# A change to a kernel

A Trainium2 kernel in Tile. Each change is traced through the code before it is run; then its result is given, and at the end why.

## The inputs

From the reference program:

~~~python
D_MODEL = 1024
BATCH = 1
SEQ = 256
DEPTH = 1
D_RNN = 1024
RNN_BLOCKS = 16
RNN_BW = D_RNN // RNN_BLOCKS
CONV_W = 4
LRU_C = 8.0
N_HEADS = 16
N_KV = 4
HEAD_DIM = 64
GROUP = N_HEADS // N_KV
WINDOW = 128
BLOCK_Q = 128
Q_DIM = N_HEADS * HEAD_DIM
KV_DIM = N_KV * HEAD_DIM
N_EXPERTS = 32
TOP_K = 4
D_FF = 1024
SWIGLU_LIMIT = 7.0
SWIGLU_ALPHA = 1.702
MOE_BLOCK = 128
EPS = 1e-6
SPLITS = (D_RNN, D_RNN, Q_DIM, KV_DIM, KV_DIM, D_MODEL, D_MODEL)
D_IN = sum(SPLITS)
DEPTH_2 = 2
GRID_W = 64
CTX_LEN = 256
CONV_CH = 512
CONV_WIDTH = 31
N_HEADS_2 = 8
V_DIM = 2 * HEAD_DIM
QK_W = N_HEADS_2 * 2 * HEAD_DIM
ATTN_W = N_HEADS_2 * V_DIM
Q_BLOCK = 128
ROPE_BASE = 10000.0
POOL_CH = 512
POOL_WINDOWS = (2, 4, 8, 16)
POOL_GROUP = POOL_CH // len(POOL_WINDOWS)
N_BRANCH = 3
D_FF_2 = -(-(8 * D_MODEL) // (3 * 256)) * 256
N_MOD = 6
COL_A = 0
COL_Q = COL_A + 2 * CONV_CH
COL_K = COL_Q + QK_W
COL_V = COL_K + QK_W
COL_P = COL_V + ATTN_W
COL_G = COL_P + POOL_CH
def setup_inputs(seed=0):
    out = dict(first_inputs(seed))
    for name, value in second_inputs(seed + 1).items():
        if name != "x":
            out[name + "_2"] = value
    return out
def setup_inputs(seed=0):
    import zlib
    import numpy as np
    out = dict(_drawn_inputs(seed))
    spreads = {}
    factors = {'norm_post_ffn': 3.899,
     'rg_b_a': 8.0,
     'rg_b_x': 8.0,
     'attn_sinks': 4.13,
     'router_b': 3.161,
     'moe_b1': 7.95,
     'moe_b2': 8.0,
     'g_pre_mix_2': 6.784,
     'g_post_mix_2': 7.201,
     'b_gate_2': 8.0,
     'conv_b_2': 8.0,
     'conv_ln_g_2': 8.0,
     'conv_ln_b_2': 8.0,
     'lam_q1_2': 8.0,
     'lam_k1_2': 8.0,
     'lam_q2_2': 4.056,
     'lam_k2_2': 4.667,
     'subln_g_2': 8.0,
     'g_pre_ffn_2': 5.383,
     'g_post_ffn_2': 7.511}
    for name, (base, spread) in spreads.items():
        noise = np.random.default_rng([zlib.crc32(name.encode()), seed]).standard_normal(out[name].shape)
        drawn = base * np.exp(spread * noise) if base else spread * noise
        out[name] = __import__('jax').numpy.asarray(drawn.astype(out[name].dtype))
    for name, factor in factors.items():
        out[name] = (out[name] * factor).astype(out[name].dtype)
    return out
~~~

## The kernel

This version passes the check below. Parts that the changes do not touch are left out, as marked.

~~~python
import math
from contextlib import ExitStack
import numpy as np
import concourse.bass as bass
import concourse.tile as tile
from concourse import mybir
F32 = mybir.dt.float32
F32R = mybir.dt.float32r
BF16 = mybir.dt.bfloat16
I32 = mybir.dt.int32
U32 = mybir.dt.uint32
AF = mybir.ActivationFunctionType
OP = mybir.AluOpType
AX = mybir.AxisListType
# ... lines 15 to 29 stand in the diff
    c = 2048 // kt
    return w.reshape(kt, 128, n // c, c // 128, 128).transpose(2, 1, 3, 0, 4).reshape(n // c, 128, 2048)
def _tm(w):
    k, n = w.shape
# ... lines 34 to 37 left out
def _consts():
    ident = np.eye(128, dtype=np.float32)
    t = np.arange(128)
    lower = (t[:, None] < t[None, :]).astype(np.float32)
    iota = np.broadcast_to(np.arange(128, dtype=np.float32), (128, 128))
    dist = (t[:, None] + 128 - np.arange(256)[None, :]).astype(np.float32)
    dist = np.where((dist >= 0) & (dist < 128), dist, np.float32(NEG)).astype(np.float32)
    dist = np.concatenate([dist, dist[:, 128:]], axis=1)
    rot = np.zeros((128, 128), np.float32)
    for m in range(128):
        if m % 32 < 16:
            rot[m + 16, m] = -1.0
        else:
            rot[m - 16, m] = 1.0
    inv = np.float32(10000.0) ** (-np.arange(0, 32, 2, dtype=np.float32) / np.float32(32))
    tok = np.arange(256)
    ang = np.zeros((64, 256), np.float32)
    for r in range(64):
        base = (tok // 64 if r < 32 else tok % 64).astype(np.float32)
        ang[r] = base * inv[r % 16]
    ang = np.concatenate([ang, ang], axis=0)
    cinv = []
    for w in WINS:
        lo = np.clip(tok - w // 2, 0, 256)
# ... lines 62 to 68 stand in the diff
        off[k] = (o, o + v.shape[1])
        o += v.shape[1]
    return np.ascontiguousarray(np.concatenate(list(parts.values()), axis=1).astype(np.float32)), off
_CST, _COFF = _consts()
def _layout(inputs):
    f = {k: np.asarray(v) for k, v in inputs.items()}
    cols, cw = {}, []
    n = 0
    def add(name, v):
        nonlocal n
        v = v.reshape(-1, 128).T
        cols[name] = (n, n + v.shape[1])
# ... lines 81 to 126 left out
        return np.repeat(b.reshape(3, 4, 1, 512), 32, axis=2).reshape(3, 128, 512)
# ... lines 128 to 144 left out
    w1 = f["moe_w1"][0].reshape(NE, 4, 2, 128, 2, 512, 2).transpose(0, 4, 1, 3, 2, 6, 5)
# ... lines 146 to 152 left out
    out["w_y2"] = np.stack([np.concatenate([_fm(f["w_attn_out_2"][l]), _fm(f["w_conv_out_2"][l]), _fm(f["w_pool_out_2"][l])])
                            for l in range(2)])
    out["wpg"] = f["w_pool_group_2"].transpose(0, 2, 1, 3).reshape(2, 128, 512)
    out["w_out2"] = np.stack([_tm(f["w_out_2"][l]) for l in range(2)])
    w = f["w_ffn_in_2"]
    out["w_f1"] = np.stack([_fm(w[l]) for l in range(2)])
    w = f["w_ffn_out_2"]
    out["w_f2a"] = np.stack([np.concatenate([_tm(w[l][0:1024]), _tm(w[l][1024:2048])]) for l in range(2)])
    out["w_f2b"] = np.stack([_tm(w[l][2048:2816]) for l in range(2)])
    return {k: np.ascontiguousarray(v) for k, v in out.items()}, cols, rows
def drain(gen):
    for _ in gen:
# ... lines 165 to 172 stand in the diff
                acc = 0.0
                break
class _Path:
# ... lines 176 to 187 stand in the diff
    def __init__(self, tc, ctx, A, cols, rows, dbg=None):
        self.tc, self.nc, self.A = tc, tc.nc, A
        self.V, self.S, self.G, self.T = tc.nc.vector, tc.nc.scalar, tc.nc.gpsimd, tc.nc.tensor
        self.coff, self.roff = cols, rows
        self.dbg = dbg
        self.px = _Path(self, ["a"], ["b"], "left")
        self.pc = _Path(self, ["c"], ["c"], "right")
        self.cp = ctx.enter_context(self.px.pool("const"))
        self.rawp = ctx.enter_context(self.px.pool("raw", RAW))
        self.hlp = ctx.enter_context(self.px.pool("hl", 4))
        self.dp = ctx.enter_context(tc.tile_pool(name="dram", bufs=1, space=bass.MemoryType.DRAM))
        self.pp = ctx.enter_context(tc.tile_pool(name="ps", bufs=1, space=PSUM))
        nc = self.nc
        ncol = A["cols"].shape[1]
        self.cols = self.cp.tile([128, ncol], F32, name="cols")
        nc.sync.dma_start(self.cols, A["cols"])
        self.pw = self.cp.tile([128, 1], F32, name="pw")
        self.V.memset(self.pw, -0.5)
        self.eps = self.cp.tile([128, 1], F32, name="eps")
# ... lines 207 to 212 stand in the diff
        t = pool.tile([128, b - a], F32, name="c_" + n)
        (eng or self.nc.sync).dma_start(t, self.A["cst"][:, a:b])
        return t
    def col(self, n, i=None):
        a, b = self.coff[n]
        return self.cols[:, a:b] if i is None else self.cols[:, a + i:a + i + 1]
    def row(self, pool, n):
        a, b = self.roff[n]
        t = pool.tile([128, b - a], F32, name="r_" + n)
        self.nc.sync.dma_start(t, self.A["rows"][:, a:b].to_broadcast([128, b - a]))
        return t
    def bank(self, tag):
# ... lines 225 to 231 stand in the diff
        return t
    def split(self, src, n=1024):
        h = self.hlp.tile([128, 1024], F32R, name="wh", tag="wh")
        l = self.hlp.tile([128, 1024], F32R, name="wl", tag="wl")
        self.S.activation(h[:, :n], src, AF.Copy)
        self.nsplit += 1
        e = self.G if self.pool_every and self.nsplit % self.pool_every == 0 else self.V
# ... lines 239 to 245 stand in the diff
            wh, wl = self.split(raw[:, half * 1024:(half + 1) * 1024])
            for ft in range(nf):
# ... lines 248 to 251 left out
                for k in range(kt):
                    w = slice((ft * kt + k) * 128, (ft * kt + k) * 128 + 128)
                    ah, al = act(k)
                    self.T.matmul(o, wh[:, w], ah, start=(k == 0), stop=False)
                    self.T.matmul(o, wh[:, w], al, start=False, stop=False)
# ... lines 257 to 264 stand in the diff
            hv.append(self.split(raw[:, k0 * 256:(k0 + n) * 256], n * 256))
        ps = p.psd().rearrange("p (a n) -> p a n", a=2)
        for t in range(2):
            for k in range(kt):
                wh, wl = hv[k // 4]
                w = slice((k % 4) * 256, (k % 4) * 256 + 256)
                ah, al = act(k)
                ah, al = ah[:, t * 128:(t + 1) * 128], al[:, t * 128:(t + 1) * 128]
                self.T.matmul(ps[:, t], ah, wh[:, w], start=(k == 0), stop=False)
# ... lines 274 to 279 stand in the diff
        self.S.activation(t, c, AF.Tanh, scale=0.5)
        self.V.scalar_tensor_tensor(s, t, 1.0, c, op0=OP.add, op1=OP.mult)
        self.V.tensor_scalar(s, s, 0.5, None, op0=OP.mult)
        return s
# ... lines 284 to 290 stand in the diff
            if k < 7:
                yield 1
# ... lines 293 to 295 left out
        if g:
            h = slice(64 * g - 64, 64 * g)
            self.V.tensor_copy(modg[h], dst[h])
        pt = self.pst().rearrange("p (b j r) -> p b j r", b=4, j=4)
        for i in range(4):
            self.T.transpose(pt[:, i].rearrange("p j r -> p (j r)"), dst[:, i * 128:(i + 1) * 128], self.ident)
        for ct, r in zip(colT, parts):
# ... lines 303 to 316 left out
        self.G.tensor_tensor(r, r, self.pw.to_broadcast([128, n]), op=OP.pow)
# ... lines 318 to 324 left out
    def transposed(self, pool, x, r, use):
# ... lines 326 to 328 left out
        for k in range(0, 8, 2):
            pt = self.pst().rearrange("p (k t) -> p k t", k=2)
# ... lines 331 to 345 left out
    def res_chunk(self, pool, st, y, G, ps, c, acc=None):
        sl = slice(c * 256, (c + 1) * 256)
        jk = pool.tile([128, 256], BF16, name="rjk", tag="rjk", bufs=2)
        src = ps
        if acc is not None:
            self.V.tensor_add(acc[:, :, sl], acc[:, :, sl], ps)
            src = acc[:, :, sl]
# ... lines 353 to 357 left out
        self.V.reduce_sum(ss, st, axis=AX.X)
# ... lines 359 to 362 left out
        if self.dbg is not None and name in self.dbg:
            self.nc.sync.dma_start(self.dbg[name], ap)
    def block1(self, x):
        nc, tc, A, V, S, G, T = self.nc, self.tc, self.A, self.V, self.S, self.G, self.T
# ... lines 367 to 373 left out
            hl = sp.tile([128, 8, 256], F32R, name="hl")
# ... lines 375 to 540 left out
    def heads1(self, at, f, qf, kz, vt, yah, yal):
        V, S, T, G = self.V, self.S, self.T, self.G
# ... lines 543 to 555 left out
        V.tensor_tensor(m, m, sk, op=OP.max)
# ... lines 557 to 568 left out
        py = self.pst()
        for hb in range(2):
            pt = self.pst()
# ... lines 572 to 584 left out
    def moe(self, x):
        nc, tc, A, V, S, G, T = self.nc, self.tc, self.A, self.V, self.S, self.G, self.T
        modT = self.modT
        p = self.px
        with ExitStack() as es:
            sp = es.enter_context(p.pool("moe"))
            A2 = sp.tile([128, 8], F32, name="A2")
            B2 = modT[:, 24:32]
            V.scalar_tensor_tensor(A2, modT[:, 32:40], 1.0, self.col("npf"), op0=OP.add, op1=OP.mult)
            b1 = sp.tile([128, 512], F32, name="b1")
            nc.sync.dma_start(b1, A["b1"])
            xn = sp.tile([128, 2, 1024], F32, name="xn2")
            acc = sp.tile([128, 2, 1024], F32, name="acc")
            posm = sp.tile([128, 2, NE], F32, name="posm")
# ... lines 599 to 604 stand in the diff
                def use(k, ps):
                    for kk in range(2):
                        i = k + kk
                        S.activation(hT[:, i, :], ps[:, kk], AF.Identity, bias=B2[:, i:i + 1], scale=A2[:, i:i + 1])
                self.transposed(rp, x, r, use)
                for a in range(2):
                    V.tensor_scalar(xn[:, a], x[:, a], r[:, a:a + 1], None, op0=OP.mult)
                b2 = rp.tile([128, 1024], F32, name="b2")
                G.memset(b2, 0.0)
                nc.sync.dma_start(b2[0:NE, :], A["b2"])
# ... lines 615 to 620 stand in the diff
                one = rp.tile([128, 1], F32, name="ones")
                V.memset(one, 1.0)
                ones = one.to_broadcast([128, 128])
                for a in range(2):
                    ps = p.pss()
                    for k in range(8):
                        T.matmul(ps[:, 0:NE], hT[:, k, a * 128:(a + 1) * 128], rw[:, k, :], start=(k == 0), stop=(k == 7))
                    V.tensor_add(lg[:, a], ps[:, 0:NE], rb)
                    v8 = rp.tile([128, 8], F32, name="v8", tag="v8")
                    i8 = rp.tile([128, 8], U32, name="i8", tag="i8")
                    f8 = rp.tile([128, 8], F32, name="f8", tag="f8")
# ... lines 632 to 634 left out
                    oh = rp.tile([128, 4, NE], F32, name="oh", tag="oh")
# ... lines 636 to 644 left out
                    V.tensor_tensor(oh, oh, v8[:, 0:4, None].to_broadcast([128, 4, NE]), op=OP.mult)
                    V.reduce_sum(gate[:, a], oh.rearrange("p j e -> p e j"), axis=AX.X)
                pc = self.pst().rearrange("p (a n) -> p a n", a=4)
                T.matmul(pc[:, 0, 0:NE], low, mask[:, 0], start=True, stop=True)
                T.matmul(pc[:, 1, 0:NE], low, mask[:, 1], start=True, stop=False)
                T.matmul(pc[:, 1, 0:NE], ones, mask[:, 0], start=False, stop=True)
                T.matmul(pc[:, 2, 0:NE], ones, mask[:, 0], start=True, stop=False)
                T.matmul(pc[:, 2, 0:NE], ones, mask[:, 1], start=False, stop=True)
# ... lines 653 to 707 stand in the diff
                ef = tp.tile([128, 1], F32, name="oef")
                ei = tp.tile([128, 1], I32, name="oei")
# ... lines 710 to 727 stand in the diff
                for a in range(2):
# ... lines 729 to 744 stand in the diff
            self.dump("ff", acc)
            st = tp.tile([128, 2, 4], F32, name="rst")
            for c in range(4):
                self.res_chunk(tp, st, acc, g2, acc[:, :, c * 256:(c + 1) * 256], c)
            self.res_end(tp, st, acc, x)
        self.dump("x2", x)
    def gather(self, tp, xn, oh, og, A2, B2):
        V, S, T = self.V, self.S, self.T
        xg = tp.tile([128, 8, 128], F32, name="xg", tag="xg")
        for k in range(0, 8, 4):
            ps = self.pst().rearrange("p (k n) -> p k n", k=4)
            for kk in range(4):
                d = slice((k + kk) * 128, (k + kk + 1) * 128)
                for a in range(2):
                    T.matmul(ps[:, kk], xn[:, a, d], oh[:, a], start=(a == 0), stop=(a == 1))
            for kk in range(4):
                S.activation(xg[:, k + kk, :], ps[:, kk], AF.Identity, bias=B2[:, k + kk:k + kk + 1],
                             scale=A2[:, k + kk:k + kk + 1])
        ct = tp.tile([128, 2, 128], F32, name="ct", tag="ct")
        pt = self.pst()[:, 0:256].rearrange("p (a n) -> p a n", a=2)
        for a in range(2):
# ... lines 766 to 792 stand in the diff
            V.tensor_scalar(g, pg, 7.0, None, op0=OP.min)
            S.activation(t, g, AF.Tanh, scale=0.851)
            V.tensor_scalar(l, pl, 7.0, -7.0, op0=OP.min, op1=OP.max)
            V.scalar_tensor_tensor(t, t, 1.0, g, op0=OP.add, op1=OP.mult)
            V.scalar_tensor_tensor(t, l, 1.0, t, op0=OP.add, op1=OP.mult)
            pt = self.pst()
# ... lines 799 to 826 stand in the diff
        mT = mod["T"][1 if own else 0]
        nm = f"{'c' if own else 'x'}{l}"
        lam_init = 0.8 - 0.6 * math.exp(-0.3 * l)
        with ExitStack() as es:
            sp = es.enter_context(p.pool(nm))
            lam2 = sp.tile([128, 2], F32, name="lam2")
            with p.pool(nm + "lam") as lp:
# ... lines 834 to 837 left out
                V.reduce_sum(lam2, lamt, axis=AX.X)
# ... lines 839 to 846 left out
            c["cw"] = cw = sp.tile([128, CONVW * 4], F32, name="cw")
# ... lines 848 to 887 left out
    def ctx_kv(self, p, l, x, mod):
        A, V, S = self.A, self.V, self.S
        wi = A["w_in2"][l]
        mT = mod["T"][1]
        with p.pool(f"kv{l}") as hp:
# ... lines 893 to 902 left out
            with p.pool(f"kvs{l}") as kp:
                for ch in range(4):
                    kc = kp.tile([128, 2, 256], F32, name="kc", tag="kc")
# ... lines 906 to 914 left out
    def ffn(self, c, act, y, g, st):
        A, V, S, T = self.A, self.V, self.S, self.T
        l, p = c["l"], c["p"]
        w1 = A["w_f1"][l]
        with p.pool(c["nm"] + "f") as hp:
            for kg, (f0, f1) in enumerate(((0, 8), (8, 16), (16, 22))):
# ... lines 921 to 937 left out
                for ci in range(4):
                    src = A["w_f2a"][l][kg * 4 + ci] if kg < 2 else A["w_f2b"][l][ci]
# ... lines 940 to 950 left out
        V, T, G = self.V, self.T, self.G
        ps = self.pst()[:, 0:256]
        T.matmul(ps, self.rot, z, start=True, stop=True)
# ... lines 954 to 958 left out
    def mixer(self, c, act, sp, modg, r, st):
        nc, tc, A, V, S, G, T = self.nc, self.tc, self.A, self.V, self.S, self.G, self.T
# ... lines 961 to 966 left out
        with ExitStack() as es:
            cp = es.enter_context(p.pool(nm + "c"))
# ... lines 969 to 971 left out
            vp = es3.enter_context(p.pool(nm + "v"))
            o = []
            cv = []
            with ExitStack() as es2:
# ... lines 976 to 986 left out
                for ch in range(4):
# ... lines 988 to 1000 left out
                    def useq(_, ps):
                        for f in range(2):
                            q = qz[f]
                            parts = [(slice(0, 64), q[0:64, 0, :]), (slice(64, 128), q[64:128, 1, :])]
# ... lines 1005 to 1011 left out
                        for f in range(2):
                            o.append(op.tile([128, 256], F32, name="o", tag="o", bufs=9))
# ... lines 1014 to 1020 left out
                    if own:
                        self.spill(l, ch, kT, v)
# ... lines 1023 to 1030 stand in the diff
            def gate(tp, j, ch):
                def use(_, ps):
                    t = tp.tile([128, 2, 256], F32, name="tg", tag="tg", bufs=3)
# ... lines 1034 to 1038 left out
            def merge(ch, ps, first=False):
                t = ta.pop(ch)
                d = m[:, ch * 2:ch * 2 + 2, :]
                if first:
                    V.scalar_tensor_tensor(d, t, 1.0, ps, op0=OP.add, op1=OP.mult)
                else:
# ... lines 1045 to 1051 stand in the diff
                S.activation(oh[:, k, :], o[k], AF.Copy)
                ol.append(op.tile([128, 256], F32R, name="ol", tag="o", bufs=9))
                V.tensor_sub(ol[k], o[k], oh[:, k, :].bitcast(F32))
            for ch in range(4):
                gate(tp, 1, ch)
                yield 1
                self.fm(p, wy[ch], lambda k: (oh[:, k, :], ol[k]), 8, lambda _, ps, ch=ch: merge(ch, ps, True))
                yield 1
            cl_ = self.norm2(c, cv, ch_, cp)
            es3.close()
            with ExitStack() as es2:
                pp = es2.enter_context(p.pool(nm + "p"))
                ph, pl = yield from self.pool2(c, act, pp)
# ... lines 1065 to 1085 left out
    def head2(self, c, tp, f, q, kT, v, nk, of):
        V, S, T = self.V, self.S, self.T
# ... lines 1088 to 1093 left out
        for b in range(2):
# ... lines 1095 to 1097 left out
            if nk == 256:
# ... lines 1099 to 1102 left out
                src = [ps[:, 0], ps[:, 1]]
            else:
                src = []
# ... lines 1106 to 1115 left out
            pt = self.pst()
            for j in range(nkt):
                T.transpose(pt[:, j * 128:(j + 1) * 128], e[0][:, j * 128:(j + 1) * 128], self.ident)
            aT = tp.tile([128, nk], F32, name="aT2", tag="aT2")
# ... lines 1120 to 1128 left out
        pt = self.pst()
        for b in range(2):
            T.transpose(pt[:, b * 128:(b + 1) * 128], o[:, b], self.ident)
        S.activation(of, pt[:, 0:256], AF.Copy, scale=sub)
    def conv2(self, c, i, act, w, cp, tp):
        A, V, S, G = self.A, self.V, self.S, self.G
        l, p, cw = c["l"], c["p"], c["cw"]
        wi = A["w_in2"][l]
        ts = tp.tile([128, 2, 256], F32, name="cg", tag="cg")
# ... lines 1138 to 1144 stand in the diff
            for f in range(2):
                k = i * 2 + f
                wk = cp.tile([128, 256], F32, name="wv", tag="wv", bufs=5)
# ... lines 1148 to 1155 stand in the diff
        yield 1
# ... lines 1157 to 1162 stand in the diff
        ps = p.pss()[:, 0:256]
        for k in range(4):
# ... lines 1165 to 1167 left out
        ps = p.pss()[:, 0:256]
        for k in range(4):
            sq = cp.tile([128, 256], F32, name="lsq", tag="lsq", bufs=2)
            S.activation(sq, w[k], AF.Square)
            T.matmul(ps, ones, sq, start=(k == 0), stop=(k == 3))
        r = cp.tile([128, 256], F32, name="lr")
        S.activation(r, ps, AF.Sqrt, bias=self.eps)
        V.reciprocal(r, r)
        wl = []
        for k in range(4):
# ... lines 1178 to 1183 left out
            wl.append(cp.tile([128, 256], F32R, name="wvl", tag="wv", bufs=5))
            V.scalar_tensor_tensor(wl[k], t, 0.5, wh[:, k, :].bitcast(F32), op0=OP.mult, op1=OP.subtract)
        return wl
    def pool2(self, c, act, cp):
        nc, A, V, S, G, T = self.nc, self.A, self.V, self.S, self.G, self.T
# ... lines 1189 to 1191 left out
        pl = cp.tile([128, 4, 256], F32R, name="pl")
# ... lines 1193 to 1208 left out
                        r2 = cp.tile([128, 272], F32, name="pr", tag="pr", bufs=2)
# ... lines 1210 to 1224 left out
    def mods(self, st, w, b, modg, T, parts, gs=(0, 1, 2)):
        for g in gs:
            yield from self.mod_group(st, w, b, g, modg, T, parts)
    def run(self, out):
        nc, A, V = self.nc, self.A, self.V
        cp, dp = self.cp, self.dp
# ... lines 1231 to 1243 left out
        for l in range(2):
            mods.append(dict(g=cp.tile([128, 512], F32, name=f"mg{l}"),
# ... lines 1246 to 1250 left out
        with self.px.pool("modp", 1) as self.modp:
            drain(self.mods(st1, A["w_ada"], A["bmod"][0], self.modg, [self.modT], [0], (0,)))
            def side_a():
                yield from self.mods(st1, A["w_ada"], A["bmod"][0], self.modg, [self.modT], [0], (1, 2))
                yield from mod_steps(0)
            side = side_a()
            drive(self.block1(x), side, 1.3)
# ... lines 1258 to 1266 stand in the diff
        with self.px.pool("modp2", 1) as self.modp:
# ... lines 1268 to 1273 stand in the diff
def kernel(**inputs):
    import concourse.bacc as _bacc
    from concourse.bass_utils import run_bass_kernel_spmd as _run
    arrays, cols, rows = _layout(inputs)
    nc = _bacc.Bacc("TRN2", target_bir_lowering=False, num_devices=1)
    A, feed = {}, {}
    for name, a in arrays.items():
        A[name] = nc.dram_tensor(f"in_{name}_dram", a.shape, mybir.dt.from_np(a.dtype), kind="ExternalInput").ap()
# ... lines 1282 to 1287 left out
~~~

## The check

Each version is built for the chip and then run in the instruction-level simulator with its race detector on. The run must end, and the outputs must be finite and agree with the reference within bounds. A version can fail by a data race, a semaphore race, a deadlock, NaN or inf, wrong values, a read of memory that it has not written, or a refusal by the build. The simulator fills memory that was never written with NaN and refuses most reads of bytes that still belong to an earlier tile. Tile gives a tile its slot at its first write; tiles of one tag take their slots in the order in which the code first writes them, while other ready work may be reordered; a deadlock over slots is found when the kernel is built.

## Change 1, to the kernel above

~~~diff
--- before.py
+++ after.py
@@ -15,15 +15,25 @@
 PSUM = bass.MemoryType.PSUM
 EPS = 1e-6
 NE = 32
-CAP = 64
+SOLOS = [[0], [1]]
+PAIRS = [[r, r + 1] for r in range(2, 16, 2)]
+QUADS = [[r, r + 1, r + 2, r + 3] for r in range(16, 32, 4)]
+CREDIT = {1: 0.0, 2: 0.25, 4: 0.75}
 BLK = 128
+SETS = QUADS + PAIRS + SOLOS
+CAPS = [0] * NE
+for _s in SETS:
+    for _r in _s:
+        CAPS[_r] = 128 // len(_s)
 NEG = 1e30
 HEADS = 16
 CONVW = 31
 WINS = (2, 4, 8, 16)
 RAW = 5
-RATIO_B = 0.46
 RATIO_C = 0.6
+START_B = 6
+PRE_C = (8, 12, 4, 2)
+POOL_EVERY = 4
 def _fm(w):
     k, n = w.shape
     kt = k // 128
@@ -62,7 +72,13 @@
         hi = np.clip(tok + w // 2, 0, 256)
         cinv.append(np.float32(1.0) / (hi - lo).astype(np.float32))
     cinv = np.broadcast_to(np.concatenate(cinv), (128, 1024))
-    parts = dict(ident=ident, lower=lower, iota=iota, dist=dist, rot=rot,
+    p32 = (t[:, None] % 32 == np.arange(32)[None, :]).astype(np.float32)
+    blk = (t[:, None] // 32 == np.arange(4)[None, :]).astype(np.float32)
+    ecol = np.where(t < NE, t, 0)[:, None].astype(np.float32)
+    key = np.broadcast_to(np.float32(NE - 1) - np.arange(NE, dtype=np.float32), (128, NE))
+    caps = np.broadcast_to(np.array(CAPS, np.float32), (128, NE))
+    rank = np.concatenate([p32, blk, ecol, key, caps], axis=1)
+    parts = dict(ident=ident, rank=rank, lower=lower, iota=iota, dist=dist, rot=rot,
                  cos=np.cos(ang), sin=np.sin(ang), cinv=cinv)
     off, o = {}, 0
     for k, v in parts.items():
@@ -165,8 +181,8 @@
         pass
 def drive(main, side, ratio):
     acc = 0.0
-    for _ in main:
-        acc += ratio
+    for w in main:
+        acc += ratio * w
         while acc >= 1.0:
             acc -= 1.0
             if next(side, None) is None:
@@ -176,12 +192,16 @@
     def __init__(self, k, dense, score, side):
         self.k, self.dense, self.score, self.side = k, dense, score, side
         self.nd = self.ns = 0
+        self.later, self.rate = [], 6
     def psd(self):
         self.nd += 1
         return self.k.bank(self.dense[self.nd % len(self.dense)])
     def pss(self):
         self.ns += 1
         return self.k.bank(self.score[self.ns % len(self.score)])
+    def spread(self, n=None):
+        for _ in range(len(self.later) if n is None else min(n, len(self.later))):
+            self.later.pop(0)()
     def pool(self, name, bufs=1):
         return self.k.tc.tile_pool(name=name, bufs=bufs, side=self.side, reuse_waits="tile")
 class _Kernel:
@@ -207,6 +227,7 @@
         self.V.memset(self.eps, EPS)
         self.ident = self.cst(self.cp, "ident")
         self.nsplit = 0
+        self.ahead = []
         self.pool_every = 0
     def cst(self, pool, n, eng=None):
         a, b = _COFF[n]
@@ -225,7 +246,11 @@
         return self.pp.tile([128, 512], F32, name="ps_" + tag, tag=tag, bufs=2)
     def pst(self):
         return self.bank("t")
-    def raw(self, src):
+    def prefetch(self, srcs):
+        self.ahead = [self.load(s) for s in srcs]
+    def raw(self, p, src):
+        return self.ahead.pop(0) if self.ahead and p is self.px else self.load(src)
+    def load(self, src):
         t = self.rawp.tile([128, 2048], F32, name="raw", tag="raw")
         n = src.shape[-1]
         self.nc.sync.dma_start(t[:, :n], src)
@@ -239,7 +264,7 @@
         e.tensor_sub(l[:, :n], src, h[:, :n].bitcast(F32))
         return h, l
     def fm(self, p, src, act, kt, use):
-        raw = self.raw(src)
+        raw = self.raw(p, src)
         nf = 8 // kt
         ps = None
         for half in range(2):
@@ -257,8 +282,9 @@
                     self.T.matmul(o, wl[:, w], ah, start=False, stop=(k == kt - 1))
                 if f % 2 == 1:
                     use(f - 1, ps)
+        p.spread(p.rate)
     def tm(self, p, src, act, kt, use):
-        raw = self.raw(src)
+        raw = self.raw(p, src)
         hv = []
         for k0 in range(0, kt, 4):
             n = min(4, kt - k0)
@@ -274,6 +300,7 @@
                 self.T.matmul(ps[:, t], al, wh[:, w], start=False, stop=False)
                 self.T.matmul(ps[:, t], ah, wl[:, w], start=False, stop=(k == kt - 1))
         use(ps)
+        p.spread(p.rate)
     def silu_cols(self, pool, c, n, name):
         t = pool.tile([128, n], F32, name=name + "t")
         s = pool.tile([128, n], F32, name=name + "s")
@@ -284,7 +311,7 @@
     def mod_group(self, st, wsrc, bsrc, g, modg, colT, parts, tag="c"):
         ps = self.bank(tag)
         for k in range(8):
-            raw = self.raw(wsrc[k * 128:(k + 1) * 128, g * 2048:(g + 1) * 2048])
+            raw = self.load(wsrc[k * 128:(k + 1) * 128, g * 2048:(g + 1) * 2048])
             for j in range(4):
                 self.T.matmul(ps[32 * j:32 * j + 32, :], st[:, k, :], raw[:, 512 * j:512 * (j + 1)],
                               start=(k == 0), stop=(k == 7), tile_position=(0, 32 * j))
@@ -599,6 +626,9 @@
             gate = sp.tile([128, 2, NE], F32, name="gate")
             cnt = sp.tile([128, NE], F32, name="cnt")
             iota = self.cst(sp, "iota")
+            Sq = sp.tile([128, 4, NE], F32, name="Sq")
+            idf = sp.tile([128, NE], F32, name="idf")
+            ids = sp.tile([128, NE], I32, name="ids")
             with p.pool("rt") as rp:
                 r = self.row_rstd(rp, x)
                 hT = rp.tile([128, 8, 256], F32, name="hT")
@@ -615,6 +645,7 @@
                 rw = rp.tile([128, 8, NE], F32, name="rw")
                 nc.sync.dma_start(rw, A["rw"].rearrange("p (k e) -> p k e", k=8))
                 low = self.cst(rp, "lower")
+                rk = self.cst(rp, "rank")
                 rb = self.row(rp, "rb")
                 lg = rp.tile([128, 2, NE], F32, name="lg")
                 mask = rp.tile([128, 2, NE], F32, name="mask")
@@ -653,55 +684,88 @@
                 V.tensor_copy(cnt, pc[:, 2, 0:NE])
                 V.scalar_tensor_tensor(posm, pc[:, 0:2, 0:NE], 1.0, mask, op0=OP.add, op1=OP.mult)
                 V.tensor_scalar(posm, posm, -1.0, None, op0=OP.add)
-                gT = rp.tile([128, 256], F32, name="gT")
+                key = rp.tile([128, NE], F32, name="key")
+                tmp = rp.tile([128, NE], F32, name="ktmp")
+                kcol = rp.tile([128, 3], F32, name="kcol")
+                V.scalar_tensor_tensor(key, cnt, float(NE), rk[:, 37:69], op0=OP.mult, op1=OP.add)
+                V.tensor_mul(tmp, key, rk[:, 0:32])
+                V.reduce_sum(kcol[:, 0:1], tmp, axis=AX.X)
+                V.tensor_scalar(tmp, key, kcol[:, 0:1], None, op0=OP.is_gt)
+                V.reduce_sum(kcol[:, 1:2], tmp, axis=AX.X)
+                V.tensor_mul(tmp, cnt, self.ident[:, 0:NE])
+                V.reduce_sum(kcol[:, 2:3], tmp, axis=AX.X)
+                S4 = rp.tile([128, NE], F32, name="S4")
+                V.tensor_scalar(S4, iota[:, 0:NE], kcol[:, 1:2], None, op0=OP.is_equal)
+                for i in range(4):
+                    V.tensor_scalar(Sq[:, i, :], S4, rk[:, 32 + i:33 + i], None, op0=OP.mult)
+                pr = self.pst().rearrange("p (a n) -> p a n", a=4)
+                T.matmul(pr[:, 0, 0:NE], rk[:, 36:37].to_broadcast([128, 128]), S4, start=True, stop=True)
+                T.matmul(pr[:, 1, 0:NE], kcol[:, 2:3].to_broadcast([128, 128]), S4, start=True, stop=True)
+                V.tensor_copy(idf, pr[:, 0, 0:NE])
+                V.tensor_copy(ids, pr[:, 0, 0:NE])
+                V.tensor_sub(cnt, pr[:, 1, 0:NE], rk[:, 69:101])
+                gT = rp.tile([128, 2, 256], F32, name="gT")
                 G.memset(gT, 0.0)
-                pt = self.pst()
+                pt = self.pst().rearrange("p (i t) -> p i t", i=2)
                 for a in range(2):
-                    T.transpose(pt[0:NE, a * 128:(a + 1) * 128], gate[:, a, :], self.ident)
-                V.tensor_copy(gT[0:NE, :], pt[0:NE, 0:256])
+                    T.transpose(pt[0:NE, 0, a * 128:(a + 1) * 128], gate[:, a, :], self.ident)
+                    T.transpose(pt[0:NE, 1, a * 128:(a + 1) * 128], posm[:, a, :], self.ident)
+                V.tensor_copy(gT[0:NE], pt[0:NE])
+                pr = self.pst().rearrange("p (a n) -> p a n", a=4)
+                for a in range(2):
+                    for i in range(2):
+                        T.matmul(pr[:, 2 * i + a, 0:NE], gT[:, i, a * 128:(a + 1) * 128], S4, start=True, stop=True)
+                V.tensor_copy(gate, pr[:, 0:2, 0:NE])
+                V.tensor_copy(posm, pr[:, 2:4, 0:NE])
                 for a in range(2):
                     for n in range(2):
                         ps = p.pss()
-                        T.matmul(ps, gT[:, a * 128:(a + 1) * 128], b2[:, n * 512:(n + 1) * 512], start=True, stop=True)
+                        T.matmul(ps, gT[:, 0, a * 128:(a + 1) * 128], b2[:, n * 512:(n + 1) * 512], start=True, stop=True)
                         S.activation(acc[:, a, n * 512:(n + 1) * 512], ps, AF.Copy)
             es2 = ExitStack()
             tp = es2.enter_context(p.pool("moet", 2))
             ov = sp.tile([128, 2, NE], F32, name="ov")
-            for i, c in enumerate((CAP, CAP + BLK)):
+            for i, c in enumerate((0, BLK)):
                 V.tensor_scalar(ov[:, i], cnt, float(c), None, op0=OP.is_gt)
             nb = sp.tile([128, 1], F32, name="nb")
             V.reduce_sum(nb, ov, axis=AX.XY)
             nbi = sp.tile([128, 1], I32, name="nbi")
             V.tensor_copy(nbi, nb)
-            for q in range(NE // 2):
-                oh = tp.tile([128, 2, 2, CAP], F32, name="ohg", tag="ohg")
-                og = tp.tile([128, 2, 2, CAP], F32, name="og", tag="og")
-                es_ = slice(2 * q, 2 * q + 2)
+            for _ in range(START_B):
+                yield 1
+            for rs in SETS:
+                n = len(rs)
+                m = 128 // n
+                oh = tp.tile([128, 2, n, m], F32, name="ohg", tag="ohg")
+                og = tp.tile([128, 2, n, m], F32, name="og", tag="og", bufs=1)
+                r0, r1 = rs[0], rs[-1] + 1
                 for a in range(2):
-                    V.tensor_tensor(oh[:, a], iota[:, None, 0:CAP].to_broadcast([128, 2, CAP]),
-                                    posm[:, a, es_, None].to_broadcast([128, 2, CAP]), op=OP.is_equal)
-                    V.tensor_tensor(og[:, a], oh[:, a], gate[:, a, es_, None].to_broadcast([128, 2, CAP]), op=OP.mult)
+                    V.tensor_tensor(oh[:, a], iota[:, None, 0:m].to_broadcast([128, n, m]),
+                                    posm[:, a, r0:r1, None].to_broadcast([128, n, m]), op=OP.is_equal)
+                    V.tensor_tensor(og[:, a], oh[:, a], gate[:, a, r0:r1, None].to_broadcast([128, n, m]), op=OP.mult)
                 oh = oh.rearrange("p a e n -> p a (e n)")
                 og = og.rearrange("p a e n -> p a (e n)")
                 xg, ct = self.gather(tp, xn, oh, og, A2, B2)
-                yield from self.experts(tp, [2 * q, 2 * q + 1], xg, b1, 64,
-                                        lambda e, c: A["w1"][e * 8 + c], lambda e, c: A["w2"][e * 4 + c],
-                                        lambda e, i: self.ident[:, i * NE + e:i * NE + e + 1].to_broadcast([128, 64]),
-                                        ct, acc)
+                sel = tp.tile([128, 4, n, m], F32, name="sel", tag="sel", bufs=1)
+                for i in range(4):
+                    G.tensor_copy(sel[:, i], Sq[:, i, r0:r1, None].to_broadcast([128, n, m]))
+                sel = sel.rearrange("p i e n -> p i (e n)")
+                ee = [nc.sync.value_load(ids[0:1, r:r + 1], min_val=0, max_val=NE - 1) for r in rs]
+                yield from self.experts(tp, self.rawp, ee, xg, b1, m,
+                                        sel, ct, acc)
             es2.close()
             self.moe_ctx = es.pop_all()
-            self.moe_state = (xn, acc, posm, gate, cnt, iota, b1, A2, B2, nbi)
+            self.moe_state = (xn, acc, posm, gate, cnt, iota, b1, A2, B2, nbi, idf)
     def moe_rest(self, x):
         nc, tc, A, V, S, G, T = self.nc, self.tc, self.A, self.V, self.S, self.G, self.T
-        xn, acc, posm, gate, cnt, iota, b1, A2, B2, nbi = self.moe_state
+        xn, acc, posm, gate, rem, iota, b1, A2, B2, nbi, idf = self.moe_state
         p = self.px
         with self.moe_ctx as es:
             tp = es.enter_context(p.pool("moeo"))
             n = nc.values_load(nbi[0:1, 0:1], min_val=0, max_val=2 * NE)
+            rk = self.cst(tp, "rank")
             base = tp.tile([128, NE], F32, name="base")
-            V.memset(base, float(CAP))
-            rem = tp.tile([128, NE], F32, name="rem")
-            V.tensor_scalar(rem, cnt, -float(CAP), None, op0=OP.add)
+            V.tensor_copy(base, rk[:, 69:101])
             with tc.For_i(0, n, 1):
                 v8 = tp.tile([128, 8], F32, name="ov8")
                 i8 = tp.tile([128, 8], U32, name="oi8")
@@ -710,18 +774,15 @@
                 V.max(v8, rem)
                 V.max_index(i8, v8, rem)
                 V.tensor_copy(ef, i8[:, 0:1])
-                V.tensor_copy(ei, i8[:, 0:1])
-                e = nc.sync.value_load(ei[0:1, 0:1], min_val=0, max_val=NE - 1)
                 one = tp.tile([128, NE], F32, name="oone")
                 V.tensor_scalar(one, iota[:, 0:NE], ef, None, op0=OP.is_equal)
-                tmp = tp.tile([128, 3, NE], F32, name="otmp")
+                tmp = tp.tile([128, 6, NE], F32, name="otmp")
                 red = tp.tile([128, 6], F32, name="ored")
-                for i, src in enumerate((posm[:, 0], posm[:, 1], base)):
+                for i, src in enumerate((posm[:, 0], posm[:, 1], base, gate[:, 0], gate[:, 1], idf)):
                     V.tensor_mul(tmp[:, i], one, src)
-                V.reduce_sum(red[:, 0:3], tmp, axis=AX.X)
-                for i, src in enumerate((gate[:, 0], gate[:, 1])):
-                    V.tensor_mul(tmp[:, i], one, src)
-                V.reduce_sum(red[:, 3:5], tmp[:, 0:2], axis=AX.X)
+                V.reduce_sum(red, tmp, axis=AX.X)
+                V.tensor_copy(ei, red[:, 5:6])
+                e = nc.sync.value_load(ei[0:1, 0:1], min_val=0, max_val=NE - 1)
                 V.tensor_scalar(red[:, 0:2], red[:, 0:2], red[:, 2:3], None, op0=OP.subtract)
                 oh = tp.tile([128, 2, BLK], F32, name="oohg")
                 og = tp.tile([128, 2, BLK], F32, name="oog")
@@ -729,16 +790,13 @@
                     V.tensor_scalar(oh[:, a], iota, red[:, a:a + 1], None, op0=OP.is_equal)
                     V.tensor_scalar(og[:, a], oh[:, a], red[:, 3 + a:4 + a], None, op0=OP.mult)
                 xg, ct = self.gather(tp, xn, oh, og, A2, B2)
-                pt = self.pst()
-                T.transpose(pt[0:NE, 0:128], one, self.ident)
+                S4 = tp.tile([128, 1], F32, name="oS4")
                 sel = tp.tile([128, 4, 128], F32, name="osel")
-                G.memset(sel, 0.0)
-                for i in range(4):
-                    V.tensor_copy(sel[i * NE:(i + 1) * NE, i, :], pt[0:NE, 0:128])
-                drain(self.experts(tp, [0], xg, b1, BLK,
-                                   lambda _, c: A["w1"][bass.ds(e * 8 + c, 1)].rearrange("a p n -> p (a n)"),
-                                   lambda _, c: A["w2"][bass.ds(e * 4 + c, 1)].rearrange("a p n -> p (a n)"),
-                                   lambda _, i: sel[:, i, :], ct, acc))
+                V.tensor_scalar(tmp[:, 0], iota[:, 0:NE], red[:, 5:6], None, op0=OP.is_equal)
+                V.tensor_mul(tmp[:, 0], tmp[:, 0], rk[:, 0:32])
+                V.reduce_sum(S4, tmp[:, 0], axis=AX.X)
+                V.tensor_scalar(sel, rk[:, 32:36, None].to_broadcast([128, 4, 128]), S4, None, op0=OP.mult)
+                drain(self.experts(tp, tp, [e], xg, b1, BLK, sel, ct, acc))
                 V.scalar_tensor_tensor(rem, one, -float(BLK), rem, op0=OP.mult, op1=OP.add)
                 V.scalar_tensor_tensor(base, one, float(BLK), base, op0=OP.mult, op1=OP.add)
             g2 = self.gain_row(tp, self.modg, 2, 0, A["post"][1:2])
@@ -766,27 +824,48 @@
             T.transpose(pt[:, a], og[:, a], self.ident)
         V.tensor_copy(ct, pt)
         return xg, ct
-    def experts(self, tp, es, xg, b1, m, w1, w2, sel, ct, acc):
-        V, S, T = self.V, self.S, self.T
+    def weights(self, pool, src, es, i):
+        nc = self.nc
+        def at(e):
+            return src[bass.ds(e, 1)].rearrange("a p n -> p (a n)")
+        if len(es) < 4:
+            ts = []
+            for e in es:
+                t = pool.tile([128, 2048], F32, name="raw", tag="raw")
+                nc.sync.dma_start(t, at(e * (src.shape[0] // NE) + i))
+                ts.append(t)
+            for j in range(2):
+                yield [t[:, j * 1024:(j + 1) * 1024] for t in ts]
+        else:
+            for j in range(2):
+                ts = []
+                for k, e in enumerate(es):
+                    if k % 2 == 0:
+                        t = pool.tile([128, 2048], F32, name="raw", tag="raw")
+                    h = t[:, (k % 2) * 1024:(k % 2) * 1024 + 1024]
+                    nc.sync.dma_start(h, at(e * (src.shape[0] // NE) + i)[:, j * 1024:(j + 1) * 1024])
+                    ts.append(h)
+                yield ts
+    def experts(self, tp, rawp, es, xg, b1, m, sel, ct, acc):
+        V, S, T, A = self.V, self.S, self.T, self.A
+        n = len(es)
+        credit = CREDIT[n] if n == 4 else CREDIT[n] / 2
         aT = tp.tile([128, 8, 128], F32, name="aT", tag="aT", bufs=1)
         for hf in range(2):
             pg = self.bank("a")
             pl = self.bank("a")
-            for i, e in enumerate(es):
-                r = slice(i * m, (i + 1) * m)
-                for j, ps in enumerate((pg, pl)):
-                    T.matmul(ps[r], sel(e, 2 * hf + j), b1, start=True, stop=False, tile_position=(0, i * m))
+            for j, ps in enumerate((pg, pl)):
+                T.matmul(ps, sel[:, 2 * hf + j], b1, start=True, stop=False)
+            k = 0
             for kc in range(4):
-                raws = [self.raw(w1(e, hf * 4 + kc)) for e in es]
-                for kk in range(2):
-                    k = kc * 2 + kk
+                for ws in self.weights(rawp, A["w1"], es, hf * 4 + kc):
                     for ps, o in ((pg, 0), (pl, 512)):
-                        for i in range(len(es)):
-                            T.matmul(ps[i * m:(i + 1) * m], xg[:, k, i * m:(i + 1) * m],
-                                     raws[i][:, kk * 1024 + o:kk * 1024 + o + 512], start=False, stop=(k == 7),
-                                     tile_position=(0, i * m))
-                if kc < 3:
-                    yield 1
+                        for i in range(n):
+                            T.matmul(ps[i * m:(i + 1) * m], xg[:, k, i * m:(i + 1) * m], ws[i][:, o:o + 512],
+                                     start=False, stop=(k == 7), tile_position=(0, i * m))
+                    k += 1
+                    if k < 8:
+                        yield credit
             g = tp.tile([128, 512], F32, name="eg", tag="eg", bufs=1)
             t = tp.tile([128, 512], F32, name="et", tag="et", bufs=1)
             l = tp.tile([128, 512], F32, name="el", tag="el", bufs=1)
@@ -799,28 +878,27 @@
             for f in range(4):
                 T.transpose(pt[:, f * 128:(f + 1) * 128], t[:, f * 128:(f + 1) * 128], self.ident)
             S.activation(aT[:, hf * 4:hf * 4 + 4, :], pt.rearrange("p (f n) -> p f n", f=4), AF.Copy, scale=0.5)
-            yield 1
+            yield credit
         py = [self.bank("b") for _ in range(2)]
+        f = 0
         for fc in range(4):
-            raws = [self.raw(w2(e, fc)) for e in es]
-            for ff in range(2):
-                f = fc * 2 + ff
-                for n in range(2):
-                    for i in range(len(es)):
-                        T.matmul(py[n][i * m:(i + 1) * m], aT[:, f, i * m:(i + 1) * m],
-                                 raws[i][:, ff * 1024 + n * 512:ff * 1024 + n * 512 + 512], start=(f == 0), stop=(f == 7),
-                                 tile_position=(0, i * m))
-            if fc < 3:
-                yield 1
+            for ws in self.weights(rawp, A["w2"], es, fc):
+                for h in range(2):
+                    for i in range(n):
+                        T.matmul(py[h][i * m:(i + 1) * m], aT[:, f, i * m:(i + 1) * m], ws[i][:, h * 512:(h + 1) * 512],
+                                 start=(f == 0), stop=(f == 7), tile_position=(0, i * m))
+                f += 1
+                if f < 8:
+                    yield credit
         y = tp.tile([128, 1024], F32, name="ey", tag="ey", bufs=1)
-        for n in range(2):
-            S.activation(y[:, n * 512:(n + 1) * 512], py[n], AF.Copy)
+        for h in range(2):
+            S.activation(y[:, h * 512:(h + 1) * 512], py[h], AF.Copy)
         for a in range(2):
-            for n in range(2):
+            for h in range(2):
                 ps = self.pst()
-                T.matmul(ps, ct[:, a, :], y[:, n * 512:(n + 1) * 512], start=True, stop=True)
-                V.tensor_add(acc[:, a, n * 512:(n + 1) * 512], acc[:, a, n * 512:(n + 1) * 512], ps)
-        yield 1
+                T.matmul(ps, ct[:, a, :], y[:, h * 512:(h + 1) * 512], start=True, stop=True)
+                V.tensor_add(acc[:, a, h * 512:(h + 1) * 512], acc[:, a, h * 512:(h + 1) * 512], ps)
+        yield credit
     def layer(self, p, l, x, mod, own, end=None):
         nc, tc, A, V, S, G, T = self.nc, self.tc, self.A, self.V, self.S, self.G, self.T
         r = 16 if own else 0
@@ -1023,8 +1101,8 @@
                     yield 1
                     self.fm(p, wi[4 + ch], act, 8, useq)
                     yield 1
-                    if ch == 2:
-                        yield from self.conv2(c, 0, act, cv, cp, vp)
+                    if ch in (0, 2):
+                        yield from self.conv2(c, ch // 2, act, cv, cp, vp)
             m = sp.tile([128, 4 * nb, 512], F32, name="m", tag="my").rearrange("p a n -> p (a n)")[:, 0:2048]
             m = m.rearrange("p (k t) -> p k t", k=8)
             ta = {}
@@ -1045,7 +1123,6 @@
                     V.scalar_tensor_tensor(t, t, 1.0, ps, op0=OP.add, op1=OP.mult)
                     V.tensor_add(d, d, t)
             tp = es3.enter_context(p.pool(nm + "ot"))
-            yield from self.conv2(c, 1, act, cv, cp, vp)
             oh = tp.tile([128, 8, 256], F32R, name="oh")
             ol = []
             for k in range(8):
@@ -1138,7 +1215,7 @@
         def use1(_, ps):
             S.activation(ts, ps, AF.Tanh, scale=0.5)
         def use2(_, ps):
-            u = tp.tile([128, 2, 286], F32, name="u", tag="u")
+            u = tp.tile([128, 2, 286], F32, name="u", tag="u", bufs=2)
             G.memset(u[:, :, 0:15], 0.0)
             G.memset(u[:, :, 271:286], 0.0)
             V.scalar_tensor_tensor(u[:, :, 15:271], ts, 1.0, ps, op0=OP.add, op1=OP.mult)
@@ -1148,8 +1225,10 @@
                 w.append(wk)
                 V.tensor_scalar(wk, u[:, f, 0:256], cw[:, k:k + 1], self.col(f"cb2{l}", k), op0=OP.mult, op1=OP.add)
                 for j in range(1, CONVW):
-                    V.scalar_tensor_tensor(wk, u[:, f, j:j + 256], cw[:, j * 4 + k:j * 4 + k + 1], wk,
-                                           op0=OP.mult, op1=OP.add)
+                    def tap(u=u, f=f, j=j, k=k, wk=wk):
+                        V.scalar_tensor_tensor(wk, u[:, f, j:j + 256], cw[:, j * 4 + k:j * 4 + k + 1], wk,
+                                               op0=OP.mult, op1=OP.add)
+                    p.later.append(tap)
         self.fm(p, wi[2 + i], act, 8, use1)
         yield 1
         self.fm(p, wi[i], act, 8, use2)
@@ -1157,6 +1236,7 @@
     def norm2(self, c, w, wh, cp):
         V, S, T = self.V, self.S, self.T
         l, p = c["l"], c["p"]
+        p.spread()
         one = cp.tile([128, 1], F32, name="ones2")
         V.memset(one, 1.0 / 512)
         ones = one.to_broadcast([128, 128])
@@ -1258,9 +1338,11 @@
             drain(side)
         xcd = dp.tile([128, 2, 1024], F32, name="xcd")
         side = self.layer(self.pc, 0, ctx, mods[0], True, end=xcd)
-        drive(self.moe(x), side, RATIO_B)
+        drive(self.moe(x), side, 1.0)
         drain(side)
+        self.prefetch([A["w_in2"][0][ch] for ch in PRE_C])
         self.moe_rest(x)
+        self.pool_every = POOL_EVERY
         def side_c():
             yield from mod_steps(1)
             yield from self.ctx_kv(self.pc, 1, xcd, mods[1])
@@ -1268,6 +1350,7 @@
             side = side_c()
             drive(self.layer(self.px, 0, x, mods[0], False), side, RATIO_C)
             drain(side)
+        self.pool_every = POOL_EVERY
         self.px.score = ["b", "c"]
         drain(self.layer(self.px, 1, x, mods[1], False))
         nc.sync.dma_start(out.rearrange("o (a p) d -> p (o a) d", p=128), x)
~~~

### Trace

**Step 1: the hunks in order.**
- Constants: `CAP` goes; `SETS`, `CAPS`, `CREDIT`, `START_B`, `PRE_C`, `POOL_EVERY` arrive.
- `_consts`: a `rank` block, 32+4+1+32+32 = 101 columns.
- `drive`: weights each yield.
- `_Path`: a `later` queue and `spread`.
- `raw(p, src)`, `load`, `prefetch`: tag `raw`, 5 slots.
- `fm`, `tm`: call `spread(6)` at the end; `mod_group` uses `load`.
- `moe`: ranks the experts by load, permutes `gate` and `posm`, sets `cnt` to the excess, loops over sets of 4, 2 or 1; new `Sq`, `idf`, `ids`, `sel`.
- `moe_rest`: works on ranks, finds the expert through `idf`, reads weights into its own `tp`.
- `weights`, `experts`: one full bias matmul, then column tiles.
- `mixer`, `conv2`, `norm2`: taps deferred; `u` gets `bufs=2`; the second convolution moves earlier.
- `run`: prefetch before `moe_rest`; `pool_every` set.

**Step 2: constants.** `PAIRS` covers ranks 2 to 15 (seven pairs), `QUADS` 16 to 31 (four), `SOLOS` 0 and 1: 32 ranks, each once. Caps are 128, 64, 32. Slices of `rk`: p32 0:32, blk 32:36, ecol 36, key 37:69, caps 69:101. Every use matches these bounds.

**Step 3: is the rank a permutation?** `key = cnt*32 + (31-e)` is distinct per expert and at most 256*32+31, below 2^24. `kcol[:,0:1]` picks the key of expert p%32; `is_gt` summed gives the number of larger keys, so 0 to 31, each once. `S4[p,r]` is 1 where rank(p%32)=r. In `pr[:,0]` the stationary `ecol` is zero for p>=32, so exactly one product survives: the expert id. `kcol[:,2:3]` uses `ident[:,0:NE]`, also zero past partition 31. Small integers times 1 give exact ids, and the int32 copy is in 0..31. `tensor_sub(cnt, pr[:,1], rk[:,69:101])` has one PSUM input, which is the limit the Trainium skill's PSUM page gives for VectorE.

**Step 4: the permutation of `gate` and `posm`.** Both are transposed into `pt[0:NE, i]`, copied to `gT[0:NE]`, the rest of which `G.memset(gT, 0.0)` zeroed. Then `pr[:, 2*i+a]` holds gates at 0,1 and positions at 2,3; the copies take `0:2` and `2:4`. Is an accumulating neighbour damaged by several `start=True` in one bank? Per the same page `first_mm` clears bits and not data, and each of these groups is a single matmul, so the data stands. The bias of `b2` uses `gT[:,0]`, still in expert order, which matches `b2`. Tag `t` has two banks; the third request (`pt`) needs `pc` free, and the last reader of `pc` is the `posm` line above. The fourth needs the first `pr`, read out by `tensor_sub`.

**Step 5: sets.** First trip: rs = 16..19, m=32, `oh` is [128,2,4,32], 256 floats. Middle: a pair, 64. Last: [1], m=128. All the same bytes. `sel[p,i,k,:] = Sq[p,i,r0+k]` is 1 where p//32=i and expert p%32 has that rank. The old selector was `ident[:, i*NE+e]`, the same row of `b1`. `G.tensor_copy` touches only SBUF, so GpSimd may do it. `sel` and `og` have one slot; their readers (bias matmuls, `ct` transposes) precede the next set in the code.

**Step 6: the accumulation in `pg`, `pl`.** `T.matmul(ps, sel[:, 2*hf+j], b1, start=True, stop=False)` writes all 128 partitions and 512 columns, setting every bit. Column tiles at 0, 32, 64, 96 then add with `start=False`; the last comes at k=7. Output partitions `i*m` equal the column position. In `py`, each tile's `start=(f==0)` clears its own quadrants: m=32 is one quadrant, so could one tile clear another? No quadrant is shared, and f=0 of all tiles precedes f=1. Only row position 0 is used.

**Step 7: weights.** `A["w1"]` has 8 blocks an expert and `A["w2"]` 4, so `shape[0]//NE` gives the old `e*8+c` and `e*4+c`. Pair: two tiles, two halves yielded. Quad: per j, tile for k=0,1 and tile for k=2,3, four half loads; `ws[i][:, o:o+512]` stays inside 1024. Live: two `raw` tiles plus one of the side path, below five. In `moe_rest` the tag lives in `tp` with one slot; the next tile is first written after both halves of the last are used, so it serialises and cannot cycle.

**Step 8: registers.** 32 `nc.sync.value_load` results are formed, four to a set, each dead after its set. How many registers the builder has, and how far the loads may move ahead, is not printed. This stays a residual risk, not a finding.

**Step 9: the overflow loop.** `rem` is excess by rank, `base` the caps. The count is blocks with excess above 0 and above 128; the largest excess is 256-32=224, two blocks, so the count is right. `tmp[:,0:6]` is fully written before `reduce_sum(red, tmp)`. `red[:,5]` is the id; `ei` copies it before `value_load`. `red[:,0:2]` loses `base`; columns 3 and 4 are the gates. `S4[p]` marks p%32=e and `sel` spreads it over blk. The tuple has 11 entries on both sides.

**Step 10: deferred taps.** Are `wk` or `u` used after release? `wk` is first written by `tensor_scalar` before its taps are queued, and its taps keep order in the list. Default arguments bind `u, f, j, k, wk`. The second `u` has its own slot. 4*30 = 120 taps; whatever remains is emitted by `p.spread()` at the top of `norm2`, before the sums read `w[k]`, and `es3.close()` follows `norm2`. `wv` needs four slots, then a fifth, as its five allow.

**Step 11: prefetch.** Four of five `raw` slots are filled with blocks 8, 12, 4, 2. `moe_rest` uses no `rawp`; `pc` and `mod_group` bypass `ahead`. Columns: 8 is K, 12 V, 4 Q, 2 the convolution gate, which `conv2(c, 0, ...)` now asks for after ch 0. The K and V calls sit in left-out lines, so their order is unseen. The fifth slot serves side loads, whose matmuls follow at once, and the first `fm` frees another.

**Step 12: space.** `moet` plus `moe` grow by about 1.8 KiB, `u` by 2288 bytes a partition; the total cannot be formed from the printed lines.

**Step 13: weighing.** No fault is certain. The riskiest new access is the column-tiled accumulation onto one full bias matmul, closed by that `start=True` matmul covering all four quadrants. What remains is SP registers, space, and unseen call order in the mixer. The forecast is that the version will pass.

Verdict before the run: it passes the check (chance of passing: 77 in 100).

### Result

The version passed the check.

## Why change 1 passed

A near version deadlocked:

~~~text
DeadlockException: Deadlock detected!
Tile wh_13833 (needed by I-13835, InstActivation from kernel.py::261) is waiting for a slot of tag 'wh' (without tag= or offset=, a tile's tag is its name) of pool 'hl' (bufs=4); all of that tag's slots are held by wh_13695, wh_13724, wh_13775, wh_13779.
Tile c_rank_13325 (needed by I-13326, InstDMACopy from kernel.py::235) is waiting for a slot of tag 'c_rank' (without tag= or offset=, a tile's tag is its name) of pool 'moeo' (bufs=1); all of that tag's slots are held by c_rank_13323.
[cut]
~~~

From that version to this one:

~~~diff
--- before.py
+++ after.py
@@ -249,6 +249,6 @@
     def prefetch(self, srcs):
         self.ahead = [self.load(s) for s in srcs]
-    def raw(self, src):
-        return self.ahead.pop(0) if self.ahead else self.load(src)
+    def raw(self, p, src):
+        return self.ahead.pop(0) if self.ahead and p is self.px else self.load(src)
     def load(self, src):
         t = self.rawp.tile([128, 2048], F32, name="raw", tag="raw")
@@ -265,5 +265,5 @@
         return h, l
     def fm(self, p, src, act, kt, use):
-        raw = self.raw(src)
+        raw = self.raw(p, src)
         nf = 8 // kt
         ps = None
@@ -285,5 +285,5 @@
         p.spread(p.rate)
     def tm(self, p, src, act, kt, use):
-        raw = self.raw(src)
+        raw = self.raw(p, src)
         hv = []
         for k0 in range(0, kt, 4):
@@ -312,5 +312,5 @@
         ps = self.bank(tag)
         for k in range(8):
-            raw = self.raw(wsrc[k * 128:(k + 1) * 128, g * 2048:(g + 1) * 2048])
+            raw = self.load(wsrc[k * 128:(k + 1) * 128, g * 2048:(g + 1) * 2048])
             for j in range(4):
                 self.T.matmul(ps[32 * j:32 * j + 32, :], st[:, k, :], raw[:, 512 * j:512 * (j + 1)],
@@ -764,6 +764,7 @@
             tp = es.enter_context(p.pool("moeo"))
             n = nc.values_load(nbi[0:1, 0:1], min_val=0, max_val=2 * NE)
-            base = self.cst(tp, "rank")[:, 69:101]
             rk = self.cst(tp, "rank")
+            base = tp.tile([128, NE], F32, name="base")
+            V.tensor_copy(base, rk[:, 69:101])
             with tc.For_i(0, n, 1):
                 v8 = tp.tile([128, 8], F32, name="ov8")
~~~

The easiest place to break is `moe_rest`, which needs the `rank` constants twice: `rk` for `p32` and `blk`, and `base`, which the loop rewrites. Pool `moeo` has one slot per tag by default, and `cst` names its tile `"c_" + n`, so every `self.cst(tp, "rank")` there has tag `c_rank`.

In the near version `base` was a slice of one such tile and `rk` a second. The message names the pair: `c_rank_13325` waits for a slot held by `c_rank_13323`. The first tile stays needed, because the loop reads `base` and ends with the `scalar_tensor_tensor` that updates it. The loop also reads `rk`, whose load cannot start. The release waits for the loop and the loop waits for the release.

This version calls `cst` once and writes `V.tensor_copy(base, rk[:, 69:101])` into a tile tagged `base`, so each of these two tags has one tile in its one slot. The rule, one slot per live tile of a tag, comes from the code's `bufs=1` and the message. The `wh_13833` entry has a higher id and is likely downstream of the stall. The build gave no program, so nothing reached a chip.

The trace in hindsight. The forecast was right, but no step counted slots for tag `c_rank` in `moeo`; step 9 took `base` as the caps and moved on. Steps 6, 7 and 10 close other large risks from printed lines.

Step 8 is false: "four to a set". The 13 sets give 16 loads in quads, 14 in pairs and 2 in solos.

Step 9 is false: "the largest excess is 256-32=224". Four choices for 256 tokens make 1024, so rank 16 holds at most 60. The largest excess is 256-64=192, at rank 2 or 3, which is still two blocks.

The result settles the build's registers and space, left open in steps 8 and 12. Step 11 rested on left-out K and V calls; a misordered prefetch would have given wrong weights.

To carry over. When a change loads a constant through a helper that derives the tag from the name, count the calls per pool against `bufs`, and ask whether the earlier tile is still read or rewritten in a later loop.
